# A change to a kernel

A Trainium2 kernel in raw Bass. Each change is traced through the code before it is run; then its result is given, and at the end why.

## The inputs

From the reference program:

~~~python
D_MODEL = 1024
BATCH = 1
SEQ = 256
DEPTH = 1
RET_HEADS = 4
RET_QK_DIM = 128
RET_V_DIM = 256
RET_CHUNK = 128
RET_QK_W = RET_HEADS * RET_QK_DIM
RET_V_W = RET_HEADS * RET_V_DIM
NA_HEADS = 8
NA_HEAD_DIM = 64
NA_W = NA_HEADS * NA_HEAD_DIM
GRID_W = 64
NA_WIN_ROWS = 8
NA_WIN_COLS = 16
NA_Q_BLOCK_COLS = 16
NA_K_BLOCK_COLS = 32
NA_REL_ROWS = 2 * NA_WIN_ROWS - 1
NA_REL_COLS = 2 * NA_WIN_COLS - 1
D_FF = 2816
RMS_EPS = 1e-6
ROPE_BASE = 10000.0
NEG_INF = -1e30
MIX_SPLITS = (RET_QK_W, RET_QK_W, RET_V_W, RET_V_W, NA_W, NA_W, NA_W, D_MODEL, D_MODEL)
MIX_IN_W = sum(MIX_SPLITS)
DEPTH_2 = 2
N_MIXERS = 2
N_MOBA_LAYERS = (DEPTH_2 + 1) // 2
N_DIFF_LAYERS = DEPTH_2 // 2
MOBA_HEAD_DIM = 64
MOBA_HEADS = D_MODEL // MOBA_HEAD_DIM
MOBA_BLOCK = 256
MOBA_TOPK = 3
MOBA_Q_CHUNK = 16
DIFF_HEAD_DIM = 64
DIFF_HEADS = D_MODEL // (2 * DIFF_HEAD_DIM)
DIFF_Q_BLOCK = 128
D_FF_2 = 4 * D_MODEL
ROPE_THETA = 500000.0
MOBA_ROT = MOBA_HEAD_DIM // 4
LN_EPS = 1e-5
def setup_inputs(seed=0):
    out = dict(first_inputs(seed))
    for name, value in second_inputs(seed + 1).items():
        if name != "x":
            out[name + "_2"] = value
    return out
def setup_inputs(seed=0):
    import zlib
    import numpy as np
    out = dict(_drawn_inputs(seed))
    spreads = {}
    factors = {'na_rel_bias': 8.0,
     'ffn2_post_norm': 3.357,
     'diff_lam_q1_2': 5.783,
     'diff_lam_k1_2': 4.168,
     'diff_lam_k2_2': 3.695,
     'diff_subln_g_2': 8.0}
    for name, (base, spread) in spreads.items():
        noise = np.random.default_rng([zlib.crc32(name.encode()), seed]).standard_normal(out[name].shape)
        drawn = base * np.exp(spread * noise) if base else spread * noise
        out[name] = __import__('jax').numpy.asarray(drawn.astype(out[name].dtype))
    for name, factor in factors.items():
        out[name] = (out[name] * factor).astype(out[name].dtype)
    return out
~~~

## The kernel

This version passes the check below. Parts that the changes do not touch are left out, as marked.

~~~python
from contextlib import ExitStack
import math
import numpy as np
import concourse.bass as bass
from concourse import mybir
ALU = mybir.AluOpType
ACT = mybir.ActivationFunctionType
AX = mybir.AxisListType
F32 = mybir.dt.float32
F32R = mybir.dt.float32r
U32 = mybir.dt.uint32
I32 = mybir.dt.int32
P = 128
SEQ = 256
NT = SEQ // P
D = 1024
KD = D // P
BANK = 512
# ... lines 19 to 121 left out
    def wait(self, eng):
        eng.wait_ge(self.sem, self.n)
def two_blocks_kernel(nc, d, out):
    with ExitStack() as ctx:
        def sb(name, shape, dt=F32):
            return ctx.enter_context(nc.sbuf_tensor(name, shape, dt))
        def sem(name):
            return ctx.enter_context(nc.semaphore(name))
        def at(name, shape, offset):
            return nc.alloc_sbuf_tensor_at(name, shape, F32R, offset=offset)
        w_base = (nc.sbuf_base + 31) // 32 * 32
        w_raw = sb("w_raw", [P, RING, UNIT])
        lo_w = at("lo_w", [P, RING, UNIT], w_base)
        hi_w = sb("hi_w", [P, RING, UNIT], F32R)
        x = sb("x", [P, NT, D])
        xT_both = sb("xT", [P, KD, 2, SEQ], F32R)
        xT_hi, xT_lo = xT_both[:, :, 0, :], xT_both[:, :, 1, :]
        hT_hi = sb("hT_hi", [P, 4, SEQ], F32R)
        hT_lo = sb("hT_lo", [P, 4, SEQ], F32R)
        aux = sb("aux", [P, 4096])
        piece_acc = sb("piece_acc", [P, 2, BANK])
        piece_sums = sb("piece_sums", [P, 16 * N_PIECE])
        area_base = (nc.sbuf_base + 31) // 32 * 32
        area = sb("area", [P, 13824])
        hT2_hi = at("hT2_hi", [P, 4, SEQ], area_base + 4 * 8192)
        hT2_lo = at("hT2_lo", [P, 4, SEQ], area_base + 4 * 9216)
        ident = sb("ident", [P, P])
        quad = sb("quad", [P, P])
        table_in = sb("table_in", [P, 8])
        ln_eps = sb("ln_eps", [P, 1])
        root = sb("root", [P, NT])
        half_var = sb("half_var", [P, NT])
        vec_cols = sb("vec_cols", [P, 96])
        adab_cols = sb("adab_cols", [P, 96])
        mod_cols = sb("mod_cols", [P, 96])
        c_act = sb("c_act", [P, KD])
        aff_a = sb("aff_a", [P, 4, KD])
        aff_b = sb("aff_b", [P, 4, KD])
        decay = sb("decay", [P, 2 * RET_H])
        dk = sb("dk", [P, 6, 2 * RET_H])
        lam = sb("lam", [P, 4])
        subln = sb("subln", [P, P])
        na_mask = sb("na_mask", [P, GRID])
        sq = sb("sq", [P, NT, 2])
        rstd = sb("rstd", [P, NT])
        sq_x = sb("sq_x", [P, NT])
        rstd_x = sb("rstd_x", [P, NT])
        newton = sb("newton", [P, 4, 4 * NT])
        moments = sb("moments", [P, NT, 2])
        head_sq = sb("head_sq", [P, 4, NT])
        head_rstd = sb("head_rstd", [P, 4 * NT])
        head_eps = sb("head_eps", [P, 4, NT])
        head_root = sb("head_root", [P, 2, 2 * NT])
        shift = sb("shift", [P, NT])
        top = sb("top", [P, 2, 2, NT])
        total = sb("total", [P, 4, 4])
        inv = sb("inv", [P, 4])
        bst = sb("bst", [P, NT, 2, 6])
        last = sb("last", [P, 8])
        rel_dram = nc.dram_tensor("rel_scratch", (REL_USED * NA_H, GRID * P), F32, kind="Internal").ap()
        head_dram = nc.dram_tensor("head_scratch", (10, 32, 32, P), F32, kind="Internal").ap()
        mod_dram = nc.dram_tensor("mod_scratch", (96, P), F32, kind="Internal").ap()
        ps = ctx.enter_context(nc.psum_tensor("ps", [P, 8 * BANK], F32))
        def bank(b, n=1):
            return ps[:, b * BANK:(b + n) * BANK]
        def part(off, n, t=None):
            v = area[:, off:off + n]
            return v if t is None else v.rearrange("p (t n) -> p t n", t=t)
        act_s = part(0, NT * MLP_B, NT)
        hid = part(1024, NT * MLP_B, NT)
        zt = part(2048, NT * D, NT)
# ... lines 193 to 199 stand in the diff
        nv = part(6144, 1024, NT)
        y_nat = part(7168, 2048, NT)
        silu_rg = [part(0, 1024, NT), part(1024, 1024, NT)]
        stage = [part(7168, 1024, NT), part(8192, 1024, NT)]
        bias = [part(10240, 512, NT), part(10752, 512, NT)]
        scr = [part(11264 + 512 * i, 512) for i in range(5)]
        ret_probs, decays = scr[0:2], scr[2:4]
        decay_tmp = scr[4]
        na_scores, na_probs, na_probsT = scr[0], scr[1:3], scr[3:5]
        late_queries, late_turned = [part(0, 1024), part(1024, 1024)], [part(8192, 1024), part(3072, 1024)]
        q2T = [v.rearrange("p (t c n) -> p c t n", c=4, t=NT) for v in late_queries]
        moba_k2T = [part(2048, 1024, 4), part(3072, 1024, 4)]
        diff_k2T = [aux[:, 3072:4096].rearrange("p (c n) -> p c n", c=4), moba_k2T[1]]
        v2 = part(4096, 2048, NT)
        stage2 = [part(6144, 1024, NT), part(7168, 1024, NT)]
        o2 = part(8192, 2048, NT)
        probs = [part(10240, 768), part(11008, 768)]
        moba_probsT = part(11776, 768)
        probs_w, diff_probsT = part(11776, 384), part(12160, 384)
        rope2_t = [part(12544 + 128 * i, 128, NT) for i in range(4)]
        causal = part(13056, 3 * P)
        rot2 = part(13440, 4 * 8 * ROT).rearrange("p (c t n) -> p c t n", c=2, t=NT)
        vec_rows, later_rows, adab_rows = area[0:32, 0:P], area[0:64, 4608:4608 + P], area[0:96, 4608 + P:4608 + 2 * P]
        rel = area[0:REL_USED * NA_H, 11264 - P:11264]
        mod_rows = piece_acc[0:96, 0, 0:P]
        row_a, row_g, row_b = (aux[:, i * D:(i + 1) * D] for i in range(3))
        ffn_hT = [(hT_hi, hT_lo, 0), (hT_hi, hT_lo, 2), (hT2_hi, hT2_lo, 0)]
        mlp_hT = [(hT_hi, hT_lo, 0), (hT2_hi, hT2_lo, 0)]
        turned_hT = [(hT_hi, hT_lo, 0), (hT_hi, hT_lo, 2), (hT2_hi, hT2_lo, 0), (hT2_hi, hT2_lo, 2)]
        turned_lo, turned_sum, turned_sq = part(0, 512, 2), part(512, 512, 2), part(1024, 512, 2)
        relu_t = [aux[:, 1024 + 512 * i:1536 + 512 * i] for i in range(2)]
        rot1 = aux[:, 2048:2304].rearrange("p (c t n) -> p c t n", c=2, t=NT)
        rope1_t = [aux[:, 2304 + 256 * i:2560 + 256 * i] for i in range(4)]
        row_ffn = part(12288, D)
        lam_in, lam_prod = part(4096, 4 * HD, 4), part(4096 + 4 * HD, HD)
        ada_mlp = part(4096, 2 * UNIT)
        squares_of = aux[:, 3584:4096].rearrange("p (t n) -> p t n", t=NT)
        quarter_f32 = [aux[:, 3072:3584], aux[:, 3584:4096]]
        sq_dump = part(0, 4 * BANK, 4)
        head_squares = piece_acc[:, 1, :].rearrange("p (t n) -> p t n", t=NT)
        w_landed = [sem(f"w_landed{i}") for i in range(RING)]
        w_hi, w_lo, w_used = sem("w_hi"), sem("w_lo"), sem("w_used")
        act_done, hid_done = sem("act_done"), sem("hid_done")
        hidT, hidT_hi, hidT_lo = sem("hidT"), sem("hidT_hi"), sem("hidT_lo")
        up_low, up_sum, up_sq = sem("up_low"), sem("up_sum"), sem("up_squared")
        turned_hi_done, turned_lo_done = sem("turned_hi"), sem("turned_lo")
        part_done = sem("part_done")
        sq_done = sem("sq_done")
        shift_done = sem("shift_done")
        x_quarter, z_quarter = sem("x_quarter"), sem("z_quarter")
        xT_done, xT_out, xT_lo_done = sem("xT_done"), sem("xT_out"), sem("xT_lo_done")
        var_done, root_done = sem("var_done"), sem("root_done")
        xT_pair, xT_lo_pair = sem("xT_pair"), sem("xT_lo_pair")
        z_half, xT_half = sem("z_half"), sem("xT_half")
        third_part_taken = sem("third_part_taken")
        xT_hi_pair, xT_hi_done = sem("xT_hi_pair"), sem("xT_hi_done")
        norm_in, norm_root = sem("norm_in"), sem("norm_root")
        chunksT = sem("chunksT")
        ch_act, ch_lo = sem("ch_act"), sem("ch_lo")
        x_new = sem("x_new")
        xsq_done, rstd_x_done = sem("xsq_done"), sem("rstd_x_done")
        proj_out = sem("proj_out")
        rot_done, headT, headT_out = sem("rot_done"), sem("headT"), sem("headT_out")
        head_turned, head_saved, head_landed = sem("head_turned"), sem("head_saved"), sem("head_landed")
        late_saved, late_landed = sem("late_saved"), sem("late_landed")
        mod_landed = [sem("mod_landed0"), sem("mod_landed1")]
        mod_step = sem("mod_step")
        piece_done, mod_sums = sem("piece_done"), sem("mod_sums")
        vec_step, pool_step = sem("vec_step"), sem("pool_step")
        ld_ident, ld_x = sem("ld_ident"), [[sem(f"ld_x{t}{h}") for h in range(2)] for t in range(NT)]
        table_zero, still_zero = sem("table_zero"), sem("still_zero")
# ... lines 271 to 442 left out
        def _(pe):
# ... lines 444 to 778 left out
            def ret_scores(h):
                pe.wait_ge(head_landed, 2 * 16)
# ... lines 781 to 799 left out
            def na_scores_of(pair):
                pe.wait_ge(head_landed, 4 * 16)
# ... lines 802 to 1007 left out
        def _(act):
# ... lines 1009 to 1228 left out
                act.activation(hi_w[:, 1, cols], w_raw[:, 1, cols], ACT.Copy).then_inc(first_hi, 1)
            act.activation(hi_w[:, 1, UNIT // 2:UNIT], w_raw[:, 1, UNIT // 2:UNIT], ACT.Copy).then_inc(w_hi, 1)
            split_hi(2)
            for t in range(NT):
                x_squares(-1, t)
            for u in range(3, AHEAD):
                split_hi(u)
            act.wait_ge(vec_out, 2)
            act.activation(c_act[:, :], vec_cols[:, C_C:C_C + KD], ACT.Silu).then_inc(c_done, 1)
            swiglu(U_FFN1, B_FFN1, 1, small_vectors)
            after_rms(S_FFN1, U_MIX, vec_cols[:, C_MIX:C_MIX + KD])
            def mix_out(b):
                name, j = MIX_BLOCKS[b]
                act.wait_ge(w_used, U_MIX + 2 * b + 2)
                if b == 0:
                    act.wait_ge(rstd_x_done, 2)
                if b in (2, 3):
                    act.wait_ge(head_turned, b - 1)
                if name == "rg" and j == 0:
                    act.wait_ge(ret_s, RET_H)
                if name == "gr":
                    act.wait_ge(gated, 2)
                if name == "gn":
                    act.wait_ge(ret_y, RET_H)
                func = {"rg": ACT.Silu, "gr": ACT.Sigmoid, "gn": ACT.Sigmoid}.get(name, ACT.Copy)
                col = slice(j * BANK, (j + 1) * BANK)
                for t in range(NT):
                    dst = {"rq": stage[0][:, t, :], "rk": stage[1][:, t, :], "nq": stage[0][:, t, :],
                           "nk": stage[1][:, t, :], "rv": v_nat[:, t, col], "nv": nv[:, t, :],
                           "rg": silu_rg[j][:, t, :], "gr": g_ret[:, t, col], "gn": g_na[:, t, col]}[name]
                    ins = act.activation(dst, bank(4 + 2 * (b % 2) + t), func, scale=rstd_x[:, t:t + 1])
                ins.then_inc(proj_out, 1)
            u = U_MIX
            for slot in range(2 * N_MIX):
                if slot % 2 == 0 and slot >= 2:
                    mix_out(slot // 2 - 1)
                if 0 <= slot - 17 < NA_H:
                    h = slot - 17
                    act.wait_ge(at_t, h + 1)
                    if h >= 2:
                        act.wait_ge(at_o, 2 * (h // 2))
                    act.activation(na_probsT[h % 2], bank(2), ACT.Copy).then_inc(at_p, 1)
                if 0 <= slot - 11 < RET_H:
                    h = slot - 11
                    act.wait_ge(ret_y, h + 1)
                    act.wait_ge(ret_sq, h)
                    if h >= 2:
                        act.wait_ge(ret_out, h - 1)
                    for t in range(NT):
                        off = (2 + h % 2) * BANK + t * RET_DV
                        ins = act.activation(squares_of[:, t, :], ps[:, off:off + RET_DV], ACT.Square,
                                             accum_out=head_sq[:, h % 2, t:t + 1])
                    ins.then_inc(ret_sq, 1)
                if slot in (5, 6, 10, 11):
                    h = (5, 6, 10, 11).index(slot)
                    act.wait_ge(exponent_done, h + 1)
                    act.activation(decays[h % 2], decays[h % 2], ACT.Exp).then_inc(decay_done, 1)
                if 0 <= slot - 15 < NA_H:
                    h = slot - 15
                    act.wait_ge(at_m, h + 1)
                    if h >= 2:
                        act.wait_ge(at_t, h - 1)
                    for t in range(NT):
                        ins = act.activation(na_probs[h % 2][:, t * SEQ:(t + 1) * SEQ], na_scores[:, t * SEQ:(t + 1) * SEQ],
                                             ACT.Exp, scale=-1.0, bias=top[:, 0, 0, t:t + 1],
                                             accum_out=total[:, h % 2, t:t + 1])
                    ins.then_inc(at_e, 1)
                if 0 <= slot - 19 < NA_H and slot % 2 == 1:
                    pair = (slot - 19) // 2
                    act.wait_ge(at_o, 2 * pair + 2)
                    act.activation(hT_hi[:, pair, :], ps[:, 3 * BANK:3 * BANK + SEQ], ACT.Copy).then_inc(ch_act, 1)
# ... lines 1300 to 1309 stand in the diff
                split_hi(u + slot + AHEAD)
            chunk_his(CH_MERGED, 4, lambda k: 6 * BANK + k * SEQ, hT_hi, 0)
            for slot in range(2 * N_MIX + 5, 2 * N_MIX + 7):
                split_hi(u + slot + AHEAD)
            chunk_his(CH_MERGED + 4, 4, lambda k: k * SEQ, xT_hi, 4)
            split_hi(U_FFN2 + 1)
            after_rms(S_MIX, U_FFN2, vec_cols[:, C_F2:C_F2 + KD])
            swiglu(U_FFN2, B_FFN2, 3)
            after_rms(S_FFN2, U_MOBA, aff_a[:, 0, :], aff_b[:, 0, :])
            def attention(u0, pb, hb, ab, ch_o, diff):
                k2T = diff_k2T if diff else moba_k2T
                def project_out(b):
                    name, j = QKV_BLOCKS[b]
                    n = 2 * j + (name == "k")
                    act.wait_ge(w_used, u0 + 2 * b + 2)
                    if n == 2 and name == "q":
                        act.wait_ge(head_turned, 6 + hb // 2 + 1)
                    if n == 3 and name == "k":
                        act.wait_ge(headT, hb // 2 + 1)
                    for t in range(NT):
                        dst = v2[:, t, j * BANK:(j + 1) * BANK] if name == "v" else stage2[n % 2][:, t, :]
                        ins = act.activation(dst, bank(4 + 2 * (b % 2) + t), ACT.Copy)
                    ins.then_inc(proj_out, 1)
                def weights_out(c):
                    act.wait_ge(at_t, ab + c + 1)
                    act.wait_ge(at_o, ab + c)
                    n = 3 * P if diff else 6 * P
                    dst = diff_probsT if diff else moba_probsT
                    act.activation(dst[:, 0:n], ps[:, 2 * BANK:2 * BANK + n], ACT.Copy).then_inc(at_p, 1)
                def exps(c):
                    act.wait_ge(at_m, ab + c + 1)
                    if diff and c >= 4:
                        act.wait_ge(at_w, c - 3)
                    elif not diff and c >= 4:
                        act.wait_ge(at_shares, c - 3)
                    for e in range(2):
                        for t, cols in enumerate([slice(0, P), slice(P, 3 * P)]):
                            pr = probs[c % 2][:, e * 3 * P:(e + 1) * 3 * P][:, cols]
                            ins = act.activation(pr, pr, ACT.Exp, scale=-1.0, bias=top[:, c % 2, e, t:t + 1],
                                                 accum_out=total[:, c % 4, 2 * e + t:2 * e + t + 1])
                    ins.then_inc(at_e, 1)
                def squares(c):
                    act.wait_ge(at_o, ab + c + 1)
                    act.wait_ge(at_sq, c)
                    act.wait_ge(at_out, c)
                    for t in range(NT):
                        off = 3 * BANK + SEQ + t * P
                        ins = act.activation(head_squares[:, t, 0:P], ps[:, off:off + P], ACT.Square,
                                             accum_out=head_sq[:, c % 4, t:t + 1])
                    ins.then_inc(at_sq, 1)
                def modulation_rows(n):
                    act.wait_ge(mod_T, n + 1)
                    rows, off = (32, 3 * BANK + SEQ) if n else (64, 3 * BANK)
                    act.activation(mod_rows[0:rows, :], ps[0:rows, off:off + P], ACT.Copy).then_inc(mod_row, 1)
                def norm_root_of(n):
                    act.wait_ge(norm_in, n + 1)
                    act.activation(head_root[:, n, :], head_sq[:, 2 * n:2 * n + 2, :].rearrange("p c t -> p (c t)"),
                                   ACT.Sqrt, scale=1.0 / P).then_inc(norm_root, 1)
                def pair_his(n):
                    base = PAIR_BANK[n] * BANK
                    chunk_his(ch_o + 2 * n, 2, lambda k: base + k * SEQ, xT_hi, 2 * n)
                def output_hi(c):
                    act.wait_ge(at_o, ab + c + 1)
                    act.activation((hT_hi if c < 4 else xT_hi)[:, c, :], ps[:, 3 * BANK + SEQ:4 * BANK], ACT.Copy)\
                       .then_inc(ch_act, 1)
                def last_heads_out():
                    act.wait_ge(headT, hb // 2 + 2)
                    act.wait_ge(headT_out, hb // 2 + 1)
                    act.wait_ge(late_saved, 64 * (hb // 2 + 2))
                    act.activation(k2T[1], bank(0, 2).rearrange("p (c n) -> p c n", c=4), ACT.Copy).then_inc(headT_out, 1)
                taken = squares if diff else output_hi
# ... lines 1381 to 1465 left out
        def _(vec):
# ... lines 1467 to 1750 left out
            def swiglu(u0, b0, first, p0, n_pieces, between=None, sums=None):
# ... lines 1752 to 1767 left out
                for i in range(N_FF - 2):
# ... lines 1769 to 1771 left out
                    if piece is not None and i > 0:
                        piece_half(piece, 0, aux)
                    hidden_lo(b, i, 2, ffn_hT[i % 3])
                    if piece is not None and i == 0:
                        piece_half(piece, 0, aux)
                    if piece is not None:
                        piece_half(piece, 1, aux)
# ... lines 1779 to 1960 left out
            for slot in range(2 * N_MIX):
# ... lines 1962 to 1974 left out
                                                  op0=ALU.mult, op1=ALU.subtract))
                    vec.tensor_reduce(top[:, 0, 0, :], na_scores.rearrange("p (t n) -> p t n", t=NT), AX.X, ALU.min)\
                       .then_inc(at_m, 1)
                if 0 <= slot - 16 < NA_H:
                    h = slot - 16
                    vec.wait_ge(at_e, h + 1)
                    vec.wait_ge(na_shares, h)
                    then(vec.reciprocal(inv[:, 0:NT], total[:, h % 2, 0:NT]))
                    both = na_probs[h % 2].rearrange("p (t n) -> p t n", t=NT)
                    vec.tensor_tensor(both, both, inv[:, 0:NT].unsqueeze(2).broadcast_to([P, NT, SEQ]), ALU.mult)\
                       .then_inc(na_shares, 1)
                if slot == 4:
                    later_vectors()
                if slot in (2, 4):
                    n = slot // 2 - 1
                    vec.wait_ge(proj_out, PB_MIX + n + 1)
                    if n == 1:
                        vec.wait_ge(rot_done, 1)
                    for t in range(NT):
                        rows = stage[n][:, t, :].rearrange("p (h c n) -> p h c n", h=RET_H, c=2)
                        a, b = rows[:, :, 0, :], rows[:, :, 1, :]
                        cos, sin = (rot1[:, i, t, :].unsqueeze(1).broadcast_to([P, RET_H, 64]) for i in range(2))
                        tm = [rope1_t[i].rearrange("p (h n) -> p h n", h=RET_H) for i in range(4)]
                        vec.tensor_tensor(tm[0], a, cos, ALU.mult)
                        vec.tensor_tensor(tm[1], b, sin, ALU.mult)
                        vec.tensor_tensor(tm[2], a, sin, ALU.mult)
                        then(vec.tensor_tensor(tm[3], b, cos, ALU.mult))
                        vec.tensor_tensor(a, tm[0], tm[1], ALU.subtract)
                        ins = vec.tensor_tensor(b, tm[2], tm[3], ALU.add)
                        if t == 0:
                            then(ins)
                    ins.then_inc(rot_done, 1)
                if slot in (2, 4, 6, 8):
                    n = slot // 2 - 1
                    vec.wait_ge(proj_out, PB_MIX + n + 1)
                    if n < 2:
                        vec.wait_ge(rot_done, n + 1)
                    if n >= 1:
                        vec.wait_ge(head_saved, 64 * n)
                    vec.transpose(turned, stage[n % 2].rearrange("p t n -> p (t n)")).then_inc(head_turned, 1)
                if 0 <= slot - 9 < RET_H:
                    h = slot - 9
                    vec.wait_ge(ret_s, h + 1)
                    vec.wait_ge(decay_done, h + 1)
                    if h >= 2:
                        vec.wait_ge(ret_y, h - 1)
                    vec.scalar_tensor_tensor(out=ret_probs[h % 2], in0=bank(h % 2), scalar=RET_DK ** -0.5,
                                             in1=decays[h % 2], op0=ALU.mult, op1=ALU.mult).then_inc(ret_p, 1)
                if slot in (5, 6, 10, 11):
                    h = (5, 6, 10, 11).index(slot)
                    if h >= 2:
                        vec.wait_ge(ret_p, h - 1)
                    then(vec.tensor_scalar(decay_tmp, relu_t[0], decay[:, h:h + 1], None, ALU.mult))
                    vec.scalar_tensor_tensor(out=decays[h % 2], in0=relu_t[1], scalar=decay[:, RET_H + h:RET_H + h + 1],
                                             in1=decay_tmp, op0=ALU.mult, op1=ALU.add).then_inc(exponent_done, 1)
                if 0 <= slot - 11 < RET_H:
                    h = slot - 11
                    vec.wait_ge(ret_sq, h + 1)
                    rsqrt(head_rstd[:, 0:NT], head_sq[:, h % 2, :], NT, 1.0 / RET_DV, RMS_EPS)
                    for t in range(NT):
                        off = (2 + h % 2) * BANK + t * RET_DV
                        ins = vec.tensor_scalar(y_nat[:, t, h * RET_DV:(h + 1) * RET_DV], ps[:, off:off + RET_DV],
                                                head_rstd[:, t:t + 1], None, ALU.mult)
                    ins.then_inc(ret_out, 1)
                if slot in (16, 18):
                    j = slot // 2 - 8
                    vec.wait_ge(proj_out, PB_MIX + 8 + j)
                    vec.wait_ge(ret_out, RET_H)
                    col = slice(j * BANK, (j + 1) * BANK)
                    vec.tensor_tensor(y_nat[:, :, col], y_nat[:, :, col], silu_rg[j], ALU.mult).then_inc(gated, 1)
# ... lines 2045 to 2052 stand in the diff
                    vec.wait_ge(ch_act, CH_NA + pair + 1)
                    vec.tensor_tensor(hT_lo[:, pair, :], ps[:, 3 * BANK:3 * BANK + SEQ], hT_hi[:, pair, :].bitcast(F32),
                                      ALU.subtract).then_inc(ch_lo, 1)
                split_lo(U_MIX + slot + AHEAD)
            def both(first):
                return bank(first, 2).rearrange("p (t n) -> p t n", t=NT)
            u = U_MIX + 2 * N_MIX
            cols = [slice(0, BANK), slice(BANK, 2 * BANK)]
# ... lines 2061 to 2067 stand in the diff
            split_lo(u + AHEAD)
            for n in range(2):
                vec.wait_ge(w_used, u + n + 1)
                vec.wait_ge(proj_out, PB_MIX + N_MIX)
                vec.tensor_tensor(g_na[:, :, cols[n]], g_na[:, :, cols[n]], both(6 - 2 * n), ALU.mult)\
                   .then_inc(half_merged, 1)
                split_lo(u + n + 1 + AHEAD)
            split_lo(u + 3 + AHEAD)
            def merge(n):
                vec.wait_ge(w_used, u + 4 + 2 * n)
                vec.wait_ge(half_merged, n + 1)
                then(vec.tensor_tensor(g_ret[:, :, cols[n]], g_ret[:, :, cols[n]], both(2 * n), ALU.mult))
                vec.tensor_tensor(g_ret[:, :, cols[n]], g_ret[:, :, cols[n]], g_na[:, :, cols[n]], ALU.add)\
                   .then_inc(merged, 1)
            merge(0)
            split_lo(u + 4 + AHEAD)
            chunk_los(CH_MERGED, 4, lambda k: 6 * BANK + k * SEQ, hT_hi, hT_lo, 0)
            split_lo(u + 5 + AHEAD)
            merge(1)
            split_lo(u + 6 + AHEAD)
            chunk_los(CH_MERGED + 4, 4, lambda k: k * SEQ, xT_hi, xT_lo, 4)
            split_lo(u + 7 + AHEAD)
            after_rms(S_MIX, U_FFN2, row_a, 1.0)
            swiglu(U_FFN2, B_FFN2, 0, PIECES[0], PIECES[1], sums=first_modulation)
            after_rms(S_FFN2, U_MOBA, row_ffn, 0.5)
            def attention(u0, pb, hb, ab, ch_o, diff):
                k2T = diff_k2T if diff else moba_k2T
                def rotate(n):
                    buf = stage2[n % 2]
                    vec.wait_ge(proj_out, pb + 3 * (n // 2) + n % 2 + 1)
                    if n == 0:
                        vec.wait_ge(ld_tab, 16 * 5)
                    vec.wait_ge(rot_done, hb + 2 + n)
                    rows = buf.rearrange("p t (h n) -> p t h n", n=HD)
                    a, b = rows[:, :, :, 0:ROT], rows[:, :, :, ROT:2 * ROT]
                    cos, sin = (rot2[:, i, :, :].rearrange("p t (h n) -> p t h n", n=ROT) for i in range(2))
                    tm = [r.rearrange("p t (h n) -> p t h n", n=ROT) for r in rope2_t]
                    vec.tensor_tensor(tm[0], a, cos, ALU.mult)
                    vec.tensor_tensor(tm[1], b, sin, ALU.mult)
                    vec.tensor_tensor(tm[2], a, sin, ALU.mult)
                    then(vec.tensor_tensor(tm[3], b, cos, ALU.mult))
                    vec.tensor_tensor(a, tm[0], tm[1], ALU.subtract)
                    vec.tensor_tensor(b, tm[2], tm[3], ALU.add).then_inc(rot_done, 1)
                    if n in (0, 2):
                        vec.wait_ge(rot_done, hb + 2 + n + 1)
                        vec.transpose(late_turned[n // 2], buf.rearrange("p t n -> p (t n)")).then_inc(head_turned, 1)
                def heads_out(n):
                    if n in (0, 2):
                        return
                    vec.wait_ge(headT, hb // 2 + n // 2 + 1)
                    vec.tensor_copy(k2T[n // 2], bank(0, 2).rearrange("p (c n) -> p c n", c=4)).then_inc(headT_out, 1)
                def scores(c):
                    vec.wait_ge(at_s, ab + c + 1)
                    if c >= 1:
                        vec.wait_ge(at_e, ab + c - 1)
                    if diff and c >= 2:
                        vec.wait_ge(at_w, c - 1)
                    elif not diff and c >= 2:
                        vec.wait_ge(at_t, ab + c - 1)
                    for e in range(2):
                        for t, cols in enumerate([slice(0, P), slice(P, 3 * P)]):
                            ins = vec.tensor_tensor_reduce(
                                out=probs[c % 2][:, e * 3 * P:(e + 1) * 3 * P][:, cols], in0=bank(e)[:, cols],
                                in1=causal[:, cols], scale=-HD ** -0.5, scalar=3.0e38, op0=ALU.add, op1=ALU.min,
                                accum_out=top[:, c % 2, e, t:t + 1])
                    ins.then_inc(at_m, 1)
                def combine(c):
                    vec.wait_ge(at_e, ab + c + 1)
                    vec.wait_ge(at_t, ab + c)
                    first, second = total[:, c % 4, 0:NT], total[:, c % 4, NT:2 * NT]
                    vec.scalar_tensor_tensor(out=head_eps[:, c % 4, :], in0=first, scalar=P * SUBLN_EPS, in1=first,
# ... lines 2139 to 2281 left out
                    split_lo(u0 + 17)
                    outputs(7)
            attention(U_MOBA, PB_MOBA, 0, NA_H, CH_MOBA_O, False)
            after_ln(S_MOBA, U_MLP1)
            mlp(U_MLP1, B_MLP1, T_MLP1, S_MOBA, PIECES[0] + PIECES[1])
            after_ln(S_MLP1, U_DIFF)
            attention(U_DIFF, PB_DIFF, 4, NA_H + 8, CH_DIFF_O, True)
            after_ln(S_DIFF, U_MLP2)
            mlp(U_MLP2, B_MLP2, T_MLP2, S_DIFF)
            finish()
        @block.gpsimd
        def _(pool):
            def vector(dst, src):
                pool.dma_start(dst, src).then_inc(ld_vec2, 16)
            pool.memset(rel[:, :], 0.0).then_inc(rel_zero, 1)
            pool.wait_ge(first_landed, 32)
            for col, name in ((C_MIX, "mix_pre_norm"), (C_F2, "ffn2_pre_norm"), (C_C, "c_2")):
                pool.dma_start(vec_rows[col:col + KD, :], d[name].rearrange("o (k p) -> (o k) p", p=P)).then_inc(ld_vec, 16)
            def const(dst, src):
                pool.dma_start(dst, src).then_inc(ld_const, 16)
            def row(dst, src):
                pool.dma_start(dst, src.to_broadcast([P, D])).then_inc(ld_row, 16)
            ada = [d["ada_w_2"][layer].rearrange("(k p) n -> p k n", p=P) for layer in range(2)]
            def modulation(p0, n, buf):
                for p in range(p0, p0 + n):
                    layer, i = p // (N_PIECE // 2), p % (N_PIECE // 2)
                    for half in range(2):
                        if p >= 1:
                            pool.wait_ge(mod_step, KD * (p - 1) + 4 * half + 4)
                        dst = buf[:, half * UNIT:(half + 1) * UNIT].rearrange("p (k n) -> p k n", k=4)
                        pool.dma_start(dst, ada[layer][:, 4 * half:4 * half + 4, i * BANK:(i + 1) * BANK])\
                            .then_inc(mod_landed[half], 16)
            pool.wait_ge(w_lo, AHEAD)
            const(decay[:, 0:RET_H], d["ret_decay_fwd"].to_broadcast([P, RET_H]))
            const(decay[:, RET_H:2 * RET_H], d["ret_decay_bwd"].to_broadcast([P, RET_H]))
            for i, name in enumerate(("diff_lam_q1_2", "diff_lam_k1_2", "diff_lam_q2_2", "diff_lam_k2_2")):
                const(lam_in[:, i, :], d[name].to_broadcast([P, HD]))
            const(subln[:, :], d["diff_subln_g_2"].to_broadcast([P, P]))
            const(na_mask[:, :], d["na_mask"])
            const(quad[:, :], d["quad"])
            vector(later_rows[0:32, :], d["ln_g_2"].rearrange("l j (k p) -> (l j k) p", p=P))
            vector(later_rows[32:64, :], d["ln_b_2"].rearrange("l j (k p) -> (l j k) p", p=P))
            vector(adab_rows[:, :], d["ada_b_2"].rearrange("l (k p) -> (l k) p", p=P))
            pool.wait_ge(w_lo, RING + 1)
            modulation(0, 4, aux)
            row(row_ffn, d["ffn1_post_norm"])
            modulation(4, PIECES[0] - 4, aux)
            pool.wait_ge(rel_zero, 1)
            pad = GRID - 1 - REL_C // 2
            for h in range(NA_H):
                pool.dma_start(rel[h * REL_USED:(h + 1) * REL_USED, pad:pad + REL_C],
                               d["na_rel_bias"][0, h, 8 - GRID_R:7 + GRID_R, :]).then_inc(rel_in, 16)
            pool.wait_ge(rel_in, 16 * NA_H)
            pool.dma_start(rel_dram.rearrange("r (q c) -> r q c", c=P),
                           rel.unsqueeze(1).broadcast_to([REL_USED * NA_H, GRID, P])).then_inc(rel_out, 16)
            pool.wait_ge(rel_out, 16)
            def bias_of(h):
                if h >= 2:
                    pool.wait_ge(at_m, h - 1)
                if h >= 1:
                    pool.wait_ge(bias_in, 64 * h)
                for r in range(GRID_R):
                    src = bass.AP(tensor=rel_dram.tensor, offset=(h * REL_USED + GRID_R - 1 - r) * GRID * P + GRID - 1,
                                  ap=[[P - 1, GRID], [GRID * P, GRID_R], [1, GRID]])
                    rows = slice((r % 2) * GRID, (r % 2 + 1) * GRID)
                    dst = bias[h % 2][rows, r // 2, :].rearrange("p (k c) -> p k c", c=GRID)
                    pool.dma_start(dst, src).then_inc(bias_in, 16)
            def heads_saved(n, src):
                pool.wait_ge(head_turned, n + 1)
                for a in range(4):
                    rows = slice(32 * a, 32 * a + 32)
# ... lines 2353 to 2363 stand in the diff
            for i in range(2):
                pool.dma_start(relu_t[i], d["relu_t"][i]).then_inc(ld_tab, 16)
            pool.dma_start(rot1.rearrange("p c t n -> p (c t n)"), d["rot1"]).then_inc(ld_tab, 16)
            for h in range(2):
                bias_of(h)
            for n in range(4):
# ... lines 2370 to 2379 stand in the diff
            modulation(PIECES[0], PIECES[1], aux)
            pool.wait_ge(x_quarter, quarter(S_FFN2, 1, 1))
            pool.dma_start(causal, d["causal"]).then_inc(ld_tab, 16)
            pool.dma_start(rot2.rearrange("p c t n -> p (c t n)"), d["rot2"]).then_inc(ld_tab, 16)
            pool.wait_ge(mod_row, 1)
            pool.dma_start(mod_dram[0:64, :], mod_rows[0:64, :]).then_inc(mod_st, 16)
            pool.wait_ge(mod_st, 16)
            for n, s in enumerate((S_MOBA, S_MLP1, S_DIFF, S_MLP2)):
                layer, j = n // 2, n % 2
                r0 = 48 * layer + 24 * j + 16
                row(row_a, mod_dram[r0:r0 + KD, :].rearrange("k p -> (k p)").unsqueeze(0))
                row(row_g, d["ln_g_2"][layer, j:j + 1, :])
                row(row_b, d["ln_b_2"][layer, j:j + 1, :])
                if s == S_MLP2:
                    continue
                if s == S_MOBA:
                    pool.wait_ge(z_quarter, 1)
                    modulation(PIECES[0] + PIECES[1], PIECES[2], ada_mlp)
                pool.wait_ge(x_new, NT * (n + 1))
                if s == S_MLP1:
                    pool.wait_ge(mod_row, 2)
                    pool.dma_start(mod_dram[64:96, :], mod_rows[0:32, :]).then_inc(mod_st, 16)
                    pool.wait_ge(mod_st, 32)
            z = zt[:, 0, half_cols(1)]
            pool.wait_ge(ld_row, 16 * 3 * (S_MLP2 - S_MOBA + 2))
            pool.wait_ge(side_normed, 1)
            pool.tensor_tensor(z, z, row_g[:, half_cols(1)], ALU.mult).then_inc(side_gated, 1)
            pool.wait_ge(side_gated, 1)
            pool.tensor_tensor(x[:, 0, half_cols(1)], z, row_b[:, half_cols(1)], ALU.add).then_inc(side_fin, 1)
def _tables():
    tok = np.arange(SEQ)
    tables = {"ident": np.eye(P, dtype=np.float32), "quad": np.tile(np.eye(32, dtype=np.float32), (4, 4))}
    qc = np.arange(P) % GRID
    start = np.clip(qc - 8, 0, GRID - 16)
    kc = np.arange(GRID)
    inside = (kc[None, :] >= start[:, None]) & (kc[None, :] < start[:, None] + 16)
    tables["na_mask"] = np.where(inside, 0.0, NEG).astype(np.float32)
    tri = np.where(np.arange(P)[None, :] <= np.arange(P)[:, None], 0.0, NEG).astype(np.float32)
    tables["causal"] = np.concatenate([tri, np.zeros_like(tri), tri], axis=1)
    dist = np.stack([tok[None, :] - (np.arange(P)[:, None] + P * m) for m in range(NT)], axis=1).reshape(P, NT * SEQ)
    tables["relu_t"] = np.stack([np.maximum(dist, 0), np.maximum(-dist, 0)]).astype(np.float32)
    def rotary(inv):
        ang = tok.astype(np.float32)[:, None] * inv[None, :]
        cs = np.stack([np.cos(ang), np.sin(ang)]).astype(np.float32)
        return cs.reshape(2, NT, P, -1).transpose(2, 0, 1, 3)
    lin = np.linspace(0.0, 1.0, RET_DK // 2, dtype=np.float32)
    tables["rot1"] = rotary((1.0 / (np.float32(10000.0) ** lin)).astype(np.float32)).reshape(P, -1)
    inv2 = np.float32(500000.0) ** (-np.arange(0, 2 * ROT, 2, dtype=np.float32) / np.float32(2 * ROT))
    r2 = rotary(inv2.astype(np.float32))
    tables["rot2"] = np.tile(r2[:, :, :, None, :], (1, 1, 1, 8, 1)).reshape(P, -1)
    return {k: np.ascontiguousarray(v) for k, v in tables.items()}
def kernel(**inputs):
    import concourse.bacc as bacc
    from concourse.bass_utils import run_bass_kernel_spmd as run
    nc = bacc.Bacc("TRN2", target_bir_lowering=False, num_devices=1)
    arrays, aps = {}, {}
    for name, value in {**inputs, **_tables()}.items():
        a = np.ascontiguousarray(value)
        arrays[f"in_{name}"] = a
        aps[name] = nc.dram_tensor(f"in_{name}", a.shape, mybir.dt.from_np(a.dtype), kind="ExternalInput").ap()
    out = nc.dram_tensor("out_0", (1, SEQ, D), F32, kind="ExternalOutput").ap()
    two_blocks_kernel(nc, aps, out)
    return run(nc, [arrays], core_ids=[0]).results[0]["out_0"]
~~~

## The check

Each version is built for the chip and then run in the instruction-level simulator with its race detector on. The run must end, and the outputs must be finite and agree with the reference within bounds. A version can fail by a data race, a semaphore race, a deadlock, NaN or inf, wrong values, a read of memory that it has not written, or a refusal by the build. The simulator fills memory that was never written with NaN and refuses most reads of bytes that still belong to an earlier tile.

## Change 1, to the kernel above

~~~diff
--- before.py
+++ after.py
@@ -193,7 +193,7 @@
         mix_heads = [part(off, 1024) for off in (0, 1024, 4096, 5120)]
         qT, kT, nqT, nkT = [v.rearrange("p (t c n) -> p c t n", c=4, t=NT) for v in mix_heads]
         turned = part(9216, 1024)
-        y_landed = [aux[:, 1024 + 1024 * j:2048 + 1024 * j] for j in range(2)]
+        y_rows = [aux[:, 1024 + 1024 * j:2048 + 1024 * j] for j in range(2)]
         g_ret = part(0, 2048, NT)
         v_nat = part(2048, 2048, NT)
         g_na = v_nat
@@ -1300,10 +1300,10 @@
                 split_hi(u + slot + AHEAD)
             mix_out(N_MIX - 1)
             for j in range(2):
-                act.wait_ge(head_landed, 16 * (4 + j + 1))
+                act.wait_ge(head_landed, 16 * 6)
                 for t in range(NT):
                     dst = xT_hi[:, 4 * j:4 * j + 4, tile(t)]
-                    src = y_landed[j].rearrange("p (t c n) -> p t c n", c=4, t=NT)[:, t]
+                    src = y_rows[j].rearrange("p (t c n) -> p t c n", c=4, t=NT)[:, t]
                     ins = act.activation(dst, src, ACT.Copy)
                 ins.then_inc(ch_act, 4)
             for slot in range(2 * N_MIX, 2 * N_MIX + 5):
@@ -2045,8 +2045,7 @@
                 if slot in (17, 19):
                     j = slot // 2 - 8
                     vec.wait_ge(gated, j + 1)
-                    vec.wait_ge(head_saved, 64 * (4 + j))
-                    vec.transpose(turned.rearrange("p (t n) -> p t n", t=NT), y_nat[:, :, j * BANK:(j + 1) * BANK])\
+                    vec.transpose(y_rows[j].rearrange("p (t n) -> p t n", t=NT), y_nat[:, :, j * BANK:(j + 1) * BANK])\
                        .then_inc(head_turned, 1)
                 if 0 <= slot - 19 < NA_H and slot % 2 == 1:
                     pair = (slot - 19) // 2
@@ -2061,7 +2060,7 @@
             for j in range(2):
                 vec.wait_ge(ch_act, CH_RET + 4 * j + 4)
                 for t in range(NT):
-                    src = y_landed[j].rearrange("p (t c n) -> p t c n", c=4, t=NT)[:, t]
+                    src = y_rows[j].rearrange("p (t c n) -> p t c n", c=4, t=NT)[:, t]
                     hi, lo = (x_part[:, 4 * j:4 * j + 4, tile(t)] for x_part in (xT_hi, xT_lo))
                     ins = vec.tensor_tensor(lo, src, hi.bitcast(F32), ALU.subtract)
                 ins.then_inc(ch_lo, 4)
@@ -2353,11 +2352,11 @@
                     pool.dma_start(head_dram[n].rearrange("y i k -> i y k")[:, :, rows],
                                    src[rows, :].rearrange("p (y j) -> p y j", j=32)).then_inc(head_saved, 16)
             def heads_loaded(n, dst):
-                pool.wait_ge(head_saved, 64 * (n + 1))
                 pool.dma_start(dst.rearrange("p (x n) -> p x n", n=P),
                                head_dram[n].rearrange("(x b) i n -> (b i) x n", b=4)).then_inc(head_landed, 16)
             def heads_exchanged(n, src, dst):
                 heads_saved(n, src)
+                pool.wait_ge(head_saved, 64 * (n + 1))
                 heads_loaded(n, dst)
             pool.wait_ge(mod_step, KD * PIECES[0])
             row(row_a, d["mix_post_norm"])
@@ -2370,10 +2369,11 @@
                 heads_exchanged(n, turned, mix_heads[n])
             for h in range(2, NA_H):
                 bias_of(h)
-                if h in (4, 6):
-                    heads_saved(2 + h // 2, turned)
-                if h in (5, 7):
-                    heads_loaded(1 + (h + 1) // 2, y_landed[(h - 5) // 2])
+            for j in range(2):
+                heads_saved(4 + j, y_rows[j])
+            pool.wait_ge(head_saved, 64 * 6)
+            for j in range(2):
+                heads_loaded(4 + j, y_rows[j])
             pool.wait_ge(x_quarter, quarter(S_MIX, 1, 1))
             row(row_ffn, d["ffn2_post_norm"])
             pool.wait_ge(xT_lo_done, quarter(S_FFN2, 1, 1))
~~~

### Trace

1. The hunks, in order.
 - Hunk 1: `y_landed` becomes `y_rows`, with the same views: aux columns 1024:2048 and 2048:3072.
 - Hunk 2 (ScalarE): the wait before each copy into `xT_hi` goes from `16 * (4 + j + 1)` to `16 * 6` on `head_landed`, and the source is renamed.
 - Hunk 3 (VectorE, slots 17 and 19): the wait `head_saved >= 64 * (4 + j)` goes, and the transpose writes `y_rows[j]` instead of `turned`.
 - Hunk 4 (VectorE): the subtraction's source is renamed.
 - Hunk 5 (GpSimd): the `head_saved` wait moves from `heads_loaded` into `heads_exchanged`.
 - Hunk 6 (GpSimd): the saves and loads of n = 4, 5 move behind the whole bias loop; both saves, one wait for 384, then both loads back into the same `y_rows`.

2. Names. Printed uses of `y_landed` were in hunks 1, 2, 4 and 6, and all are changed. `heads_loaded` is local to the GpSimd function, which is printed whole outside the diff. Its callers are `heads_exchanged`, which keeps its wait, and the new loop, which has its own. Nothing is left without a wait.

3. Shape and legality of the new transpose. `y_rows[j].rearrange("p (t n) -> p t n", t=NT)` is [128, 2, 512] float32 in SBUF, as `turned` was. The input is `y_nat[:, :, j * BANK:(j + 1) * BANK]`, [128, 2, 512]. Both start at partition 0. The Trainium skill describes the VectorE transpose as independent 32×32 blocks going to SBUF; 512 columns and 128 partitions divide by 32. Only the address changes, and aux column 1024 or 2048 is 4-byte aligned. Input and output do not overlap, since `y_nat` is in `area`.

4. Earlier tenants of aux 1024:3072. Does the earlier write, now at slot 17, hit live data?
 - `relu_t` is 1024:1536 and 1536:2048. VectorE reads it at slots 5, 6, 10, 11. Last reads: slot 11, h = 3.
 - `rot1` is 2048:2304, and `rope1_t` is 2304:3328. VectorE uses them at slots 2 and 4.
 - `row_a` is 0:1024, `squares_of` is 3584:4096: disjoint.
 - `row_g` and `row_b` share the range but are loaded by the late loop, after FFN2.
 
 All earlier readers are VectorE itself, so slots 17 and 19 come later in one strict-FIFO queue. Is completion also covered? After the slot 11 read, `exponent_done` reaches 4, and ScalarE waits for it before raising `decay_done` to 4. At slot 12, h = 3, VectorE runs `vec.wait_ge(decay_done, h + 1)`. The `relu_t` reads had therefore completed before slot 17. Rotation users finish as well: `rot_done` is waited on in slots 2 and 4, before their transposes. The table DMAs landed before VectorE consumed them; the exact `ld_tab` wait is in left-out lines, but it must precede slots 2 and 5, which stand unchanged.

5. The removed VectorE wait. `head_saved >= 64 * (4 + j)` kept the transpose from overwriting `turned` while an earlier save still read it. The transpose no longer writes `turned`. For `y_rows[0]` and `y_rows[1]` no save precedes the write; they are separate buffers, so the write at slot 19 does not meet the save of `y_rows[0]` either. Did the wait also order `y_nat`? That region, 7168:9216, is shared with `stage`, but `y_nat` is first written at slot 11, before the removed wait. It could not have served there. The input's own RAW is held by `vec.wait_ge(gated, j + 1)`, which stays.

6. Saves on GpSimd. `heads_saved(4, y_rows[0])` waits `head_turned >= 5`. The four transposes at slots 2, 4, 6, 8 give 1 to 4, slot 17 gives 5 and slot 19 gives 6. The four partition blocks add 16 each, so n = 4 takes `head_saved` from 256 to 320 and n = 5 to 384. Each save starts after its writer's completion. It reads the same source shape as before.

7. Loads back into the buffers that the saves read. Could a load overwrite rows of `y_rows` still being read? The Trainium skill warns that two DMAs through one engine or queue are not ordered. `pool.wait_ge(head_saved, 64 * 6)` asks for 384, which is the total of every increment issued by then. It cannot be met by a partial mix: all saves of n = 0 to 5 must have finished. That orders both the SBUF reads and the writes of `head_dram[4]` and `[5]` before the loads. The two loads have disjoint targets. This closes the in-place exchange.

8. `head_landed`. Four exchanges give 64, the two loads 80 and 96. With both loads in flight, 80 could be met by a mix of their partial increments; ScalarE now waits for 96 for both j, which needs all of both. PE waits are `2 * 16` and `4 * 16`. Can the late loads help fill 64? `bias_of(7)` waits `at_m >= 6`, and that count needs `na_scores_of`, whose wait for 64 has passed, before GpSimd reaches the loads. The first four exchanges are unchanged in their waits. No increment meets the wrong wait.

9. Consumers. ScalarE copies into `xT_hi` after 96 and adds 4 to `ch_act` per j. VectorE waits `CH_RET + 4 * j + 4` before reading the renamed source, so it too follows the landing. The layout read, `p (t c n)` on 1024 columns, is unchanged, and each load rewrites all 128 × 1024 elements with the exchanged blocks. Values agree with the former route through `turned`.

10. Deadlock. GpSimd now does biases 2 to 7 first. `bias_of(h)` waits for `at_m >= h - 1` and its own `bias_in`. For h = 7 that is `at_m >= 6`, produced within the 26-slot loop on VectorE. VectorE needs `bias_in`, `at_e` and others there, but no save or load of n = 4, 5. Removing the slot-17 wait cuts a dependence. `head_turned >= 6` comes at slot 19, unconditioned by GpSimd's later work. ScalarE's wait for 96 stands after `mix_out(N_MIX - 1)`, so all slots' ScalarE work, including the exponentials for the last head, is issued before it. VectorE's wait for `ch_act` likewise follows its slots. PE's order lies in left-out lines, but its NA work does not need the retention rows by any printed wait, and removing bias stalls does not add a need. No cycle is visible.

11. Reuse afterwards. `modulation(PIECES[0], PIECES[1], aux)` overwrites 1024:3072, but sits behind `x_quarter` of S_MIX and `xT_lo_done` of S_FFN2. Those depend on the merged projection, which consumes the xT halves computed from `y_rows`. So the last ScalarE and VectorE reads are done. `turned` had its final save reads completed by the `head_saved >= 256` wait in `heads_exchanged(3, ...)`, before anything later takes 9216:10240.

12. Weighing. No certain or possible fault was found. The riskiest new access is the load that overwrites `y_rows[j]`, the very bytes its save read; `pool.wait_ge(head_saved, 64 * 6)` closes it. Next is the early VectorE write over `relu_t`, closed by `vec.wait_ge(decay_done, h + 1)` at slot 12. What remains is an unprinted reader of aux in the slot loop. The forecast is a pass.

Verdict before the run: it passes the check (chance of passing: 90 in 100).

### Result

The version passed the check. It also gave the right result on a Trainium2 chip.

## Why change 1 passed

A near version failed with a semaphore race:

~~~text
SemaphoreRace: Pool (I-11013) waits for semaphore $149 head_saved >= 320, which can be met by Pool (I-11003) (incremented it to 272), Pool (I-11004) (incremented it to 288), Pool (I-11005) (incremented it to 304), Pool (I-11006) (incremented it to 320) and also by Pool (I-11008) (incremented it to 336), Pool (I-11009) (incremented it to 352), Pool (I-11010) (incremented it to 368), Pool (I-11011) (incremented it to 384): on hardware the wait may pass after either.
~~~

From that version to this one:

~~~diff
--- before.py
+++ after.py
@@ -1301,5 +1301,5 @@
             mix_out(N_MIX - 1)
             for j in range(2):
-                act.wait_ge(head_landed, 16 * (4 + j + 1))
+                act.wait_ge(head_landed, 16 * 6)
                 for t in range(NT):
                     dst = xT_hi[:, 4 * j:4 * j + 4, tile(t)]
@@ -2353,9 +2353,9 @@
                                    src[rows, :].rearrange("p (y j) -> p y j", j=32)).then_inc(head_saved, 16)
             def heads_loaded(n, dst):
-                pool.wait_ge(head_saved, 64 * (n + 1))
                 pool.dma_start(dst.rearrange("p (x n) -> p x n", n=P),
                                head_dram[n].rearrange("(x b) i n -> (b i) x n", b=4)).then_inc(head_landed, 16)
             def heads_exchanged(n, src, dst):
                 heads_saved(n, src)
+                pool.wait_ge(head_saved, 64 * (n + 1))
                 heads_loaded(n, dst)
             pool.wait_ge(mod_step, KD * PIECES[0])
@@ -2372,4 +2372,5 @@
             for j in range(2):
                 heads_saved(4 + j, y_rows[j])
+            pool.wait_ge(head_saved, 64 * 6)
             for j in range(2):
                 heads_loaded(4 + j, y_rows[j])
~~~

The easiest place to break is the pair of loads back into `y_rows`. Both saves are now issued before either load, so eight DMA increments of 16 are outstanding on `head_saved`, taking it from 256 to 384. Only the full total says that a given save has finished.

`pool.wait_ge(head_saved, 64 * 6)` asks for that total, 384, so both saves have read `y_rows` and written `head_dram` before either load starts.

The near version kept `pool.wait_ge(head_saved, 64 * (n + 1))` inside `heads_loaded`, which for n = 4 is 320. The message says this can be met by I-11003 to I-11006 and also by I-11008 to I-11011; these are likely the saves of n = 4 and n = 5. The Trainium skill's DMA page gives the same rule: with two DMAs in flight on one semaphore, a later one's increments can fill an earlier one's count.

In the kernel before the change, the 320 wait was safe because the save of n = 5 was issued only after it.

`act.wait_ge(head_landed, 16 * 6)` treats the two loads alike: the near version still waited there for 80, which by the same rule could be met by a mix of both loads in flight, though its message reports only the wait on `head_saved`. The early transpose over `relu_t` is held by `vec.wait_ge(decay_done, h + 1)`.

The trace in hindsight. The forecast was right. Step 7 decided it: 384 is the total of every increment issued, which is what the near version's 320 lacked; step 8 applied the same test to 80 against 96.

Steps 4, 8, 10 and 11 lean partly on left-out lines: the exact `ld_tab` wait, the chain from `na_scores_of` to `at_m`, the PE order, and what sets `xT_lo_done`. The pass settles their doubts for the simulator: no deadlock, no race on `aux`, no stray reader of the old `turned`. The separate chip run gave the right result, which shows the values there, not every ordering.

To carry over. When a change issues several DMAs on one semaphore before waiting, check that each wait asks for the total of all increments then outstanding, except those ordered after the wait or after the increments it counts; a per-transfer count that was sound when transfers alternated with waits can now be met by the wrong one.
